# A change to a kernel

A Trainium2 kernel in raw Bass. Each change is traced through the code before it is run; then its result is given, and at the end why.

## The inputs

From the reference program:

~~~python
D_MODEL = 1024
BATCH = 1
SEQ = 2048
DEPTH = 1
RET_HEADS = 4
RET_DK = 128
RET_DV = 128
RET_WIDTH = RET_HEADS * RET_DV
RET_CHUNK = 128
ATT_HEADS = 8
ATT_KV_HEADS = 2
ATT_HEAD_DIM = 64
ATT_WIDTH = ATT_HEADS * ATT_HEAD_DIM
ATT_KV_WIDTH = ATT_KV_HEADS * ATT_HEAD_DIM
WINDOW = 128
ATT_BLOCK = 128
D_MIX = RET_WIDTH + ATT_WIDTH
SPLIT_SIZES = (RET_HEADS * RET_DK, RET_HEADS * RET_DK, RET_WIDTH, RET_WIDTH,
               ATT_WIDTH, ATT_KV_WIDTH, ATT_KV_WIDTH, ATT_WIDTH)
IN_COLS = sum(SPLIT_SIZES)
EPS = 1e-6
NEG_BIG = -1e30
kernel_name = "hymba_retention_swa_sink_sandwich"
_drawn_inputs = setup_inputs
def setup_inputs(seed: int = 0) -> dict:
    key = jax.random.key(seed)
    ks = jax.random.split(key, 7)
    x = jax.random.normal(ks[0], (BATCH, SEQ, D_MODEL), jnp.float32)
    g_pre = 1.0 + 0.02 * jax.random.normal(ks[1], (D_MODEL,), jnp.float32)
    w_in = jax.random.normal(ks[2], (D_MODEL, IN_COLS), jnp.float32) * D_MODEL ** -0.5
    sinks = 0.5 * jax.random.normal(ks[3], (ATT_HEADS,), jnp.float32)
    w_out = jax.random.normal(ks[4], (D_MIX, D_MODEL), jnp.float32) * D_MIX ** -0.5
    g_post = 1.0 + 0.02 * jax.random.normal(ks[5], (D_MODEL,), jnp.float32)
    return {"x": x, "g_pre": g_pre, "w_in": w_in, "sinks": sinks,
            "w_out": w_out, "g_post": g_post}
def setup_inputs(seed=0):
    import zlib
    import numpy as np
    out = dict(_drawn_inputs(seed))
    spreads = {}
    factors = {'sinks': 3.831, 'g_post': 3.816}
    for name, (base, spread) in spreads.items():
        noise = np.random.default_rng([zlib.crc32(name.encode()), seed]).standard_normal(out[name].shape)
        drawn = base * np.exp(spread * noise) if base else spread * noise
        out[name] = __import__('jax').numpy.asarray(drawn.astype(out[name].dtype))
    for name, factor in factors.items():
        out[name] = (out[name] * factor).astype(out[name].dtype)
    return out
~~~

## The kernel

This version passes the check below. Parts that the changes do not touch are left out, as marked.

~~~python
from contextlib import ExitStack
import concourse.bass as bass
from concourse import mybir
F32 = mybir.dt.float32
F32R = mybir.dt.float32r
BF16 = mybir.dt.bfloat16
ALU = mybir.AluOpType
ACT = mybir.ActivationFunctionType
P = 128
SEQ = 2048
DM = 1024
KT = DM // P
SEC = 512
# ... lines 14 to 16 left out
PER_SEC = SEC // P
TILES = SEQ // P
EPS = 1e-6
NEG = -1e30
KEYS = 2 * P
COL = {"rq": 0, "rk": 512, "rv": 1024, "rg": 1536, "aq": 2048, "ak": 2560, "av": 2688, "ag": 2816}
A_UNITS = [("aq", 0), ("rg", 0), ("ag", 0), ("aq", 1), ("rg", 1), ("ag", 1)]
B_UNITS = [("rk", 0), ("rv", 0), ("rq", 0), ("rk", 1), ("rv", 1), ("rq", 1)]
K_UNITS = [("ak", 0), ("av", 0), ("ak", 1), ("av", 1)]
GROUPS = {"A": ["aq", "rg", "ag"], "B": ["rk", "rv", "rq"], "K": ["ak", "av"]}
HALF_GROUPS = 3 + 2 + 6 * HEADS - 3
HALF_UNITS = 2 * HALF_GROUPS
IN_GROUPS = 2 * HALF_GROUPS
# ... lines 30 to 37 left out
class Phase:
    def __init__(self, kind, t, j):
# ... lines 40 to 43 left out
        first = isinstance(j, int) and j == 0 and kind == "B"
# ... lines 45 to 50 left out
    def raw(self, g):
# ... lines 52 to 54 left out
def nth(p, sec):
    return 2 * p + sec + 1
def hybrid_layer(nc, x, g_pre, w_in, sinks, w_out, g_post, consts, mix, out):
    ctx = ExitStack()
    with ctx:
        def sb(name, shape, dt=F32):
            return ctx.enter_context(nc.sbuf_tensor(name, shape, dt))
        def sem(name):
            return ctx.enter_context(nc.semaphore(name))
        cst = sb("cst", [P, C_ALL])
        ident = sb("ident", [P, P])
        gain = sb("gain", [P, DM])
        sink_all = sb("sink_all", [P, 2, HEADS])
# ... lines 68 to 74 stand in the diff
        rq_t = sb("rq_t", [P, HALF])
        aq_t = sb("aq_t", [P, HALF])
        gate = {"rg": sb("rgate", [P, HALF]), "ag": sb("agate", [P, HALF])}
# ... lines 78 to 103 left out
        xss = sb("xss", [P, 2, 2])
        xz = sb("xz", [P, 2])
        xr = sb("xr", [P, 2])
        credit = sb("credit", [P, 4])
        ticket = sb("ticket", [P, 1])
        proj = [ctx.enter_context(nc.psum_tensor(f"proj{i}", [P, SEC], F32)) for i in range(2)]
        ps_a, ps_b, ps_c, ps_d, ps_e, ps_f = [
            ctx.enter_context(nc.psum_tensor(f"ps_{i}", [P, SEC], F32)) for i in "abcdef"]
        const_in = sem("const_in")
# ... lines 113 to 119 stand in the diff
        x_normed = sem("x_normed")
        x_turned = sem("x_turned")
        x_hi = sem("x_hi")
        x_lo = sem("x_lo")
        raw_in = [sem(f"raw_in{i}") for i in range(2)]
# ... lines 125 to 130 stand in the diff
        gated = {k: sem(f"gated_{k}") for k in ("rg", "ag")}
        v_turned = sem("v_turned")
        v_kept = sem("v_kept")
# ... lines 134 to 149 left out
        combined = {k: sem(f"combined_{k}") for k in ("rg", "ag")}
        stored = {k: [sem(f"stored_{k}{i}") for i in range(2)] for k in ("rg", "ag")}
# ... lines 152 to 161 left out
        oatt_scaled = sem("oatt_scaled")
        att_turned = sem("att_turned")
# ... lines 164 to 176 stand in the diff
        w_out_v = w_out.rearrange("(k p) c -> p k c", p=P)
        w_out_pair = w_out[4 * P:, :].rearrange("(h k q) c -> h q k c", h=2, k=HEADS)
        n_tok = {"rg": 0, "ag": HEADS}
        def hbuf(t, sec):
            return (2 * t + sec) % 3
# ... lines 182 to 190 stand in the diff
            def load_w(ph, g):
                kind, j, b = ph.groups[g], ph.j, ph.raw(g)
                if not (isinstance(ph.w, int) and ph.w + g < 2):
                    sp.wait_ge(w_ready, ph.w + g - 1)
                dst = wraw[:, b, :, :]
                if kind in ("aq", "ag"):
                    for h in range(2):
                        src = w_in_v[:, :, bass.ds(COL[kind] + 256 * h + 64 * j, 64)]
                        sp.dma_start(dst[:, :, 64 * h:64 * h + 64], src).then_inc(raw_in[b], 16)
                else:
                    col = COL[kind] if kind in ("ak", "av") else COL[kind] + P * j
                    for h in (1, 0):
# ... lines 203 to 211 stand in the diff
                dst = mix[tile:tile + PER_SEC, :, bass.ds(n_tok[kind] + j, 1), :]
                sp.dma_start(dst.rearrange("i p g n -> p (i g) n"),
                             gate[kind][:, SEC * sec:SEC * (sec + 1)].rearrange("p (i n) -> p i n", n=P)
# ... lines 215 to 221 stand in the diff
                    sp.dma_start(wraw[64 * h:64 * h + 64, b, 4:8, :],
                                 w_out_pair[h, :, :, cols]).then_inc(wout_in[b], 16)
            first = Phase("B", 0, 0)
# ... lines 225 to 244 stand in the diff
                nxt = Phase("A", t, 0)
                for g in range(3):
                    load_w(nxt, g)
                with sp.Fori(0, HEADS - 1) as j:
# ... lines 249 to 255 left out
                    load_w(nxt, 0)
                    load_w(nxt, 1)
                    store("ag", t, j, 0)
                    load_w(nxt, 2)
# ... lines 260 to 271 stand in the diff
            def load_mix(i):
                if i >= 2:
                    sp.wait_ge(mix_ready, i - 1)
                else:
# ... lines 276 to 316 stand in the diff
        def _(pool):
            nc.gpsimd.memset(minus_half[:, :], -0.5).then_inc(halves_made, 1)
            nc.gpsimd.memset(ident[:, :], 0.0).then_inc(ident_made, 1)
# ... lines 320 to 322 left out
            def split_group(ph, g, used):
                s, b = ph.slot(g), ph.raw(g)
                pool.wait_ge(raw_in[b], 32 * ((ph.w0 + g) // 2 + 1) + 16 * (ph.w - ph.w0))
                if used is not None:
                    pool.wait_ge(unit_done, used)
                nc.gpsimd.tensor_tensor(ticket[:, :], minus_half[:, 0:1], minus_half[:, 0:1], ALU.mult)
                nc.gpsimd.tensor_copy(wslot[:, s, 0, :, :], wraw[:, b, :, :]).then_inc(w_hi, 1)
# ... lines 330 to 335 stand in the diff
                                        minus_half[:, 0:1], ALU.pow).then_inc(x_rs, 1)
            def ret_power(p, sec):
                pool.wait_ge(var_ready, nth(p, sec))
                cs = slice(PER_SEC * sec, PER_SEC * (sec + 1))
                nc.gpsimd.tensor_tensor(rvar[:, cs], zvar[:, cs], minus_half[:, :],
# ... lines 341 to 354 stand in the diff
                for g in range(2):
# ... lines 356 to 361 stand in the diff
                    cur, nxt = Phase("A", t, j), Phase("B", t, j + 1)
                    ret_power(cur.p, 0)
                    split_group(nxt, 0, cur.group_used(0))
                    ret_power(cur.p, 1)
                    split_group(nxt, 1, cur.group_used(1))
                    split_group(nxt, 2, cur.group_used(2))
                    cur, nxt = nxt, Phase("A", t, j + 1)
                    for g in range(3):
# ... lines 370 to 432 stand in the diff
                kind, sec = units[u]
                g = ph.groups.index(kind)
                if half == 0:
                    if bank_free is not None:
                        pe.wait_ge(*bank_free)
                    if sec == 0:
                        pe.wait_ge(w_ready, ph.w + g + 1)
                w, h = ph.slot(g), hbuf(ph.t, sec)
                bank = proj[u % 2]
                for k in range(4 * half, 4 * half + 4):
                    for wp, hp in ((0, 0), (0, 1), (1, 0)):
                        last = nc.tensor.matmul(bank[:, :], wslot[:, w, wp, k, :], big[:, h, hp, k, :],
                                                start=(k == 0 and wp + hp == 0), stop=(k == KT - 1 and wp == 1))
                if half == 1:
                    last.then_inc(unit_done, 1)
            def evacuated(kind, sec, p):
                return (gated if kind in gated else copied)[kind], nth(p, sec)
# ... lines 450 to 513 left out
            def att_steps(p, t, s):
                if 0 <= s - 4 < CHUNKS:
                    att_turn_o(p, s - 4)
                if 0 <= s - 3 < CHUNKS:
                    att_sum(p, t, s - 3)
                if 0 <= s - 2 < CHUNKS:
                    att_turn_p(p, t, s - 2)
                if s < CHUNKS:
                    att_score(p, t, s)
# ... lines 523 to 559 left out
            def turn_v(t, sec):
                pe.wait_ge(copied["av"], nth(t, sec))
                if sec == 1:
                    pe.wait_ge(v_kept, nth(t, 0))
                for b in range(PER_SEC):
                    at = SEC * sec + P * b
                    last = nc.tensor.transpose(ps_f[:, P * b:P * (b + 1)], aq_t[:, at:at + P], ident[:, :])
                last.then_inc(v_turned, 1)
# ... lines 568 to 574 stand in the diff
                    unit_half(ph, K_UNITS, s, free)
                pe.wait_ge(copied["ak"], nth(t, 1))
# ... lines 577 to 580 left out
            for t in range(2):
                phase_b(t, 0, 0, None if t == 0 else 3)
                phase_k(t)
# ... lines 584 to 630 stand in the diff
                act.wait_ge(unit_done, ph.u + u + 1)
                if kind in ("rg", "ag"):
                    act.wait_ge(stored[kind][sec], 16 * ph.p + 16)
                    nc.scalar.activation(gate[kind][:, cols], bank[:, :], ACT.Tanh,
                                         scale=0.5).then_inc(tanh_done[kind], 1)
                    return
                dst = {"rk": rk_t, "rv": rv_t, "rq": rq_t, "aq": aq_t, "av": aq_t, "ak": ak_t}[kind]
                if kind == "ak":
                    cols = slice(P + SEC * sec, P + SEC * (sec + 1))
                if kind == "aq":
                    nc.scalar.activation(dst[:, cols], bank[:, :], ACT.Copy,
                                         scale=0.125).then_inc(copied[kind], 1)
                else:
                    nc.scalar.copy(dst[:, cols], bank[:, :]).then_inc(copied[kind], 1)
# ... lines 645 to 649 left out
            def att_exp(p, t, b):
                act.wait_ge(max_ready, CHUNKS * p + b + 1)
                lo = P if t == 0 and b == 0 else 0
                for h in range(2):
                    s = score[:, b % 2, h, lo:KEYS + 1]
                    last = nc.scalar.activation(s, s, ACT.Exp, bias=ntop[:, b % 2, h:h + 1],
                                                accum_out=esum[:, b % 4, h:h + 1])
                last.then_inc(exp_done, 1)
            def att_copy_p(p, t, b):
                act.wait_ge(p_turned, CHUNKS * p + b + 1)
                lo = 1 if t == 0 and b == 0 else 0
# ... lines 661 to 663 left out
            def att_steps(p, t, s):
                if 0 <= s - 2 < CHUNKS:
# ... lines 666 to 672 stand in the diff
                    if s >= 2 and s % 2 == 0:
                        evacuate(ph, A_UNITS, s // 2 - 1)
                    if s < CHUNKS:
# ... lines 676 to 685 stand in the diff
                for s in range(12):
                    if s >= 2 and s % 2 == 0:
                        evacuate(ph, B_UNITS, s // 2 - 1)
                    if att_p is not None:
                        att_steps(att_p, att_t, s)
                    elif s < 4:
# ... lines 692 to 697 stand in the diff
                nc.scalar.copy(av_n[:, 1 + PER_SEC * sec:1 + PER_SEC * (sec + 1), :],
                               ps_f[:, :].rearrange("p (b n) -> p b n", n=P)).then_inc(v_kept, 1)
            def phase_k(t):
                ph = Phase("K", t, 0)
                if t == 1:
# ... lines 703 to 753 stand in the diff
                nc.vector.memset(credit[:, i:i + 1], 0.0).then_inc(stored[k][sec], 16)
            def x_norm(i):
                b = i % 2
                dve.wait_ge(x_squared, i + 1)
                if i >= 2:
                    dve.wait_ge(x_rs, i - 1)
# ... lines 760 to 770 stand in the diff
                                            bank[:, :].rearrange("p (k n) -> p k n", n=P),
                                            big[:, b, 0, ks, at:at + P], ALU.subtract).then_inc(x_lo, 1)
            def make_gate(kind, p, sec):
                g = gate[kind][:, SEC * sec:SEC * (sec + 1)]
                bank = proj[A_UNITS.index((kind, sec)) % 2]
                dve.wait_ge(tanh_done[kind], nth(p, sec))
                nc.vector.scalar_tensor_tensor(out=g, in0=g, scalar=1.0, in1=bank[:, :], op0=ALU.add,
                                               op1=ALU.mult).then_inc(gated[kind], 1)
            def combine(kind, p, sec):
                g = gate[kind][:, SEC * sec:SEC * (sec + 1)]
                if kind == "rg":
                    dve.wait_ge(ret_turned, nth(p, sec))
# ... lines 783 to 824 left out
            def att_bias(p, t, b):
                dve.wait_ge(att_scored, CHUNKS * p + b + 1)
                lo = P if t == 0 and b == 0 else 0
                par = b % 2
                nc.vector.tensor_copy(score[:, par, :, KEYS], sink[:, :])
                for h, bank in ((0, ps_a), (1, ps_b)):
                    last = nc.vector.tensor_tensor_reduce(score[:, par, h, lo:KEYS], bank[:, lo:KEYS],
# ... lines 832 to 837 left out
            def att_scale(p, b):
# ... lines 839 to 843 left out
                nc.vector.scalar_tensor_tensor(
# ... lines 845 to 847 left out
                    op0=ALU.mult, op1=ALU.mult).then_inc(oatt_scaled, 1)
            def att_start(p, j):
# ... lines 850 to 852 left out
                for h in range(2):
                    nc.vector.tensor_scalar(bias[:, h, :], cst[:, C_DIST:C_DIST + KEYS],
                                            cb[:, H_SLOPE + h:H_SLOPE + h + 1], None,
                                            ALU.mult).then_inc(bias_made, 1)
                dve.wait_ge(bias_made, 2 * p + 2)
            def att_steps(p, t, s):
                if s == 8:
                    combine("ag", p, 0)
                if 0 <= s - 3 < CHUNKS:
# ... lines 862 to 868 stand in the diff
                load_state(t, j, p)
                dve.wait_ge(ret_consts, p + 1)
                for s in range(12):
                    if s == 4:
                        make_gate("rg", p, 0)
                    if s == 6:
# ... lines 875 to 882 stand in the diff
                        ret_mask(p, s)
                    if 0 <= s - 1 < CHUNKS:
                        ret_stats(p, s - 1)
                    if s == 4:
                        ret_var(p, 0)
                    if s == 6:
                        ret_norm(p, 0)
                    if s == 8:
                        ret_var(p, 1)
                        dve.wait_ge(state_ready, (CHUNKS + 1) * (p + 1))
                        combine("rg", p, 0)
# ... lines 894 to 954 stand in the diff
    i = np.arange(P)
# ... lines 956 to 969 left out
def kernel(x, g_pre, w_in, sinks, w_out, g_post):
# ... lines 971 to 979 left out
    mix = nc.dram_tensor("mix", (TILES, P, 2 * HEADS, P), F32, kind="Internal").ap()
# ... lines 981 to 984 left out
~~~

## The check

Each version is built for the chip and then run in the instruction-level simulator with its race detector on. The run must end, and the outputs must be finite and agree with the reference within bounds. A version can fail by a data race, a semaphore race, a deadlock, NaN or inf, wrong values, a read of memory that it has not written, or a refusal by the build. The simulator fills memory that was never written with NaN and refuses most reads of bytes that still belong to an earlier tile. The race detector takes semaphore waits and drains, with what follows from them, as order. Queue order serves between TensorE's matmuls and transposes, except in the row-tile case below; on another engine it does not order a compute instruction's write after an earlier compute instruction's read, whatever the distance. It also counts as data races, when nothing orders them, two engines on one PSUM bank and 32-partition quadrant, reads included; two matmuls from different row tiles of one tiling mode into one bank and quadrant; and two Pool instructions in which different Q7 cores both read or both write the same 16 partitions, the cores being counted from each operand's start partition. A wait on an engine's compute instruction covers its earlier compute instructions. Most reads of SBUF or PSUM bytes last written under another tensor's name are refused, padding included.

## Change 1, to the kernel above

~~~diff
--- before.py
+++ after.py
@@ -68,7 +68,7 @@
         big = sb("big", [P, 3, 2, KT, SEC], F32R)
         wslot = sb("wslot", [P, 3, 2, KT, P], F32R)
         wraw = sb("wraw", [P, 2, KT, P])
-        xt = sb("xt", [P, 2, DM])
+        xt = sb("xt", [P, 4, DM])
         junk = sb("junk", [P, DM], BF16)
         rk_t = sb("rk_t", [P, HALF])
         rv_t = sb("rv_t", [P, HALF])
@@ -113,7 +113,7 @@
         gain_in = sem("gain_in")
         ident_made = sem("ident_made")
         halves_made = sem("halves_made")
-        x_in = [sem(f"x_in{i}") for i in range(2)]
+        x_in = [sem(f"x_in{i}") for i in range(4)]
         x_squared = sem("x_squared")
         x_var = sem("x_var")
         x_rs = sem("x_rs")
@@ -125,6 +125,7 @@
         wout_in = [sem(f"wout_in{i}") for i in range(2)]
         w_hi = sem("w_hi")
         w_ready = sem("w_ready")
+        w_out_ready = sem("w_out_ready")
         unit_done = sem("unit_done")
         copied = {k: sem(f"copied_{k}") for k in ("rk", "rv", "rq", "aq", "ak", "av")}
         tanh_done = {k: sem(f"tanh_{k}") for k in ("rg", "ag")}
@@ -164,13 +165,13 @@
         mix_in = [sem(f"mix_in{i}") for i in range(2)]
         mix_hi = sem("mix_hi")
         mix_ready = sem("mix_ready")
-        res_in = [sem(f"res_in{i}") for i in range(2)]
+        res_in = [sem(f"res_in{i}") for i in range(4)]
         out_done = sem("out_done")
+        out_squared = sem("out_squared")
         out_copied = sem("out_copied")
         out_ms = sem("out_ms")
         out_var = sem("out_var")
         out_rs = sem("out_rs")
-        out_scaled = sem("out_scaled")
         out_added = sem("out_added")
         out_stored = [sem(f"out_stored{i}") for i in range(2)]
         w_in_v = w_in.rearrange("(k p) c -> p k c", p=P)
@@ -182,9 +183,18 @@
         mix_raw = [rk_t[:, :], rv_t[:, :]]
         out_sb = [rq_t[:, :], o_ret[:, :, :].rearrange("p c d -> p (c d)")]
         def mix_split(i, part):
-            return big[:, 2, part, :, 2 * P * (i % 2):2 * P * (i % 2) + P]
+            return big[:, 2, part, :, P * (i % 4):P * (i % 4) + P]
         def w_out_at(c):
             return 1 if c == 0 else 0
+        def w_out_parts(q):
+            cols = slice(P * (q % 4), P * (q % 4) + P)
+            return [big[:, w_out_at(q // 4), part, :, cols] for part in range(2)]
+        def x_banks(i):
+            return (ps_c, ps_d) if i < 12 and i % 2 == 0 else (ps_e, ps_f)
+        out_units = [(0, 0), (1, 0), (0, 1), (1, 1)] + [(i, c) for i in range(2, TILES) for c in range(2)]
+        out_banks = [proj[0], proj[1], ps_f]
+        def tile_done(i):
+            return out_units.index((i, 1)) + 1
         block = ctx.enter_context(nc.Block())
         @block.sync
         def _(sp):
@@ -203,9 +213,9 @@
                         src = w_in_v[:, 4 * h:4 * h + 4, bass.ds(col, P)]
                         sp.dma_start(dst[:, 4 * h:4 * h + 4, :], src).then_inc(raw_in[b], 16)
             def load_x(i):
-                if i >= 2:
-                    sp.wait_ge(x_turned, i - 1)
-                sp.dma_start(xt[:, i % 2, :], x[i * P:(i + 1) * P, :]).then_inc(x_in[i % 2], 16)
+                if i >= 4:
+                    sp.wait_ge(x_turned, i - 3)
+                sp.dma_start(xt[:, i % 4, :], x[i * P:(i + 1) * P, :]).then_inc(x_in[i % 4], 16)
             def store(kind, t, j, sec):
                 sp.wait_ge(combined[kind], nth(4 * t + j, sec))
                 tile = PER_SEC * (2 * t + sec)
@@ -215,7 +225,10 @@
                              ).then_inc(stored[kind][sec], 16)
             def load_w_out(q):
                 b = (IN_GROUPS + q) % 2
-                sp.wait_ge(w_ready, IN_GROUPS + q - 1)
+                if q < 6:
+                    sp.wait_ge(w_ready, IN_GROUPS + q - 1)
+                else:
+                    sp.wait_ge(w_out_ready, q - 5)
                 cols = slice(q * P, (q + 1) * P)
                 sp.dma_start(wraw[:, b, 0:4, :], w_out_v[:, 0:4, cols]).then_inc(wout_in[b], 16)
                 for h in range(2):
@@ -225,20 +238,28 @@
             load_x(0)
             sp.dma_start(gain[:, :], g_pre.partition_broadcast(P)).then_inc(gain_in, 16)
             load_x(1)
+            load_x(2)
+            load_w(first, 0)
+            load_x(3)
+            load_w(first, 1)
+            load_x(4)
+            load_x(5)
+            load_x(6)
             sp.dma_start(cst[:, :], consts).then_inc(const_in, 16)
             sp.dma_start(sink_all[:, :, :].rearrange("p a b -> p (a b)"),
                          sinks.partition_broadcast(P)).then_inc(const_in, 16)
-            load_w(first, 0)
-            load_w(first, 1)
-            load_x(2)
-            load_x(3)
             load_w(first, 2)
-            for i in range(4, 8):
-                load_x(i)
+            load_x(7)
             for t in range(2):
                 nxt = Phase("K", t, 0)
+                if t == 0:
+                    for i in range(8, 12):
+                        load_x(i)
                 load_w(nxt, 0)
                 load_w(nxt, 1)
+                if t == 0:
+                    for i in range(12, 16):
+                        load_x(i)
                 if t == 1:
                     store("ag", 0, 3, 0)
                     store("ag", 0, 3, 1)
@@ -260,12 +281,8 @@
                     store("ag", t, j, 1)
                 if t == 0:
                     nxt = Phase("B", 1, 0)
-                    for i in range(8, 12):
-                        load_x(i)
                     load_w(nxt, 0)
                     load_w(nxt, 1)
-                    for i in range(12, 16):
-                        load_x(i)
                     store("rg", 0, 3, 0)
                     load_w(nxt, 2)
                     store("rg", 0, 3, 1)
@@ -276,41 +293,44 @@
                     sp.wait_ge(ret_summed, 8 * CHUNKS)
                 sp.dma_start(mix_raw[i % 2].rearrange("p (g n) -> p g n", n=P),
                              mix[i, :, :, :]).then_inc(mix_in[i % 2], 16)
-                if i >= 2:
-                    sp.wait_ge(out_added, i - 1)
+            def load_res(i):
+                if i >= 4:
+                    sp.wait_ge(out_added, i - 3)
                 else:
                     sp.wait_ge(x_turned, TILES)
-                sp.dma_start(xt[:, i % 2, :], x[i * P:(i + 1) * P, :]).then_inc(res_in[i % 2], 16)
+                sp.dma_start(xt[:, i % 4, :], x[i * P:(i + 1) * P, :]).then_inc(res_in[i % 4], 16)
             def store_out(i):
                 sp.wait_ge(out_added, i + 1)
                 sp.dma_start(out[i * P:(i + 1) * P, :], out_sb[i % 2]).then_inc(out_stored[i % 2], 16)
             sp.wait_ge(x_normed, TILES)
             sp.dma_start(gain[:, :], g_post.partition_broadcast(P)).then_inc(gain_in, 16)
-            for q in range(4):
+            for q in range(6):
                 load_w_out(q)
+            for i in range(3):
+                load_res(i)
             store("rg", 1, 3, 0)
-            load_w_out(4)
-            load_w_out(5)
-            store("rg", 1, 3, 1)
             for sec in range(2):
                 for k in ("rg", "ag"):
                     sp.wait_ge(stored[k][sec], 16 * (HEADS + 1))
             load_mix(0)
             load_mix(1)
+            store("rg", 1, 3, 1)
             load_w_out(6)
             load_w_out(7)
-            store("ag", 1, 3, 0)
             load_mix(2)
-            store("ag", 1, 3, 1)
             load_mix(3)
             for i in range(TILES):
-                if i >= 2 and i + 2 < TILES:
-                    if i + 2 == TILES // 2:
+                if i + 4 < TILES:
+                    if i + 4 == TILES // 2:
                         for sec in range(2):
                             for k in ("rg", "ag"):
                                 sp.wait_ge(stored[k][sec], 16 * (2 * HEADS + 1))
-                    load_mix(i + 2)
+                    load_mix(i + 4)
                 store_out(i)
+                if i + 3 < TILES:
+                    load_res(i + 3)
+                if i in (1, 2):
+                    store("ag", 1, 3, i - 1)
             for i in range(2):
                 sp.wait_ge(out_stored[i], 16 * TILES // 2)
         @block.gpsimd
@@ -330,6 +350,10 @@
                 pool.wait_ge(w_hi, ph.w + g + 1)
                 nc.gpsimd.tensor_tensor(wslot[:, s, 1, :, :], wraw[:, b, :, :], wslot[:, s, 0, :, :],
                                         ALU.subtract).then_inc(w_ready, 1)
+            def split_low(sem_in, count, dst, w):
+                pool.wait_ge(sem_in, count)
+                pool.wait_ge(w_hi, w + 1)
+                nc.gpsimd.tensor_tensor(dst[1], wraw[:, w % 2, :, :], dst[0], ALU.subtract).then_inc(w_ready, 1)
             def x_power(i):
                 pool.wait_ge(x_var, i + 1)
                 nc.gpsimd.tensor_tensor(xr[:, i % 2:i % 2 + 1], xz[:, i % 2:i % 2 + 1],
@@ -341,14 +365,13 @@
                                         ALU.pow).then_inc(rvar_ready, 1)
             pool.wait_ge(halves_made, 1)
             first = Phase("B", 0, 0)
-            x_power(0)
-            x_power(1)
-            split_group(first, 0, None)
-            x_power(2)
-            split_group(first, 1, None)
-            x_power(3)
-            split_group(first, 2, None)
-            for i in range(4, 8):
+            for i in range(4):
+                x_power(i)
+            for g in range(3):
+                split_low(raw_in[g % 2], 32 * (g // 2 + 1),
+                          (wslot[:, g, 0, :, :], wslot[:, g, 1, :, :]), g)
+                x_power(4 + g)
+            for i in range(7, 12):
                 x_power(i)
             for t in range(2):
                 cur, nxt = Phase("B", t, 0), Phase("K", t, 0)
@@ -356,6 +379,9 @@
                     split_group(nxt, g, cur.group_used(g))
                 cur, nxt = nxt, Phase("A", t, 0)
                 split_group(nxt, 0, cur.u)
+                if t == 0:
+                    for i in range(12, 16):
+                        x_power(i)
                 split_group(nxt, 1, cur.group_used(0))
                 split_group(nxt, 2, cur.group_used(1))
                 with pool.Fori(0, HEADS - 1) as j:
@@ -370,63 +396,40 @@
                         split_group(nxt, g, cur.group_used(g))
                 if t == 0:
                     cur, nxt = Phase("A", 0, 3), Phase("B", 1, 0)
-                    for i in range(8, 13):
-                        x_power(i)
                     ret_power(3, 0)
-                    x_power(13)
-                    x_power(14)
-                    x_power(15)
                     split_group(nxt, 0, cur.group_used(0))
                     ret_power(3, 1)
                     split_group(nxt, 1, cur.group_used(1))
                     split_group(nxt, 2, cur.group_used(2))
-            def split_w_out(q):
-                b, w, c = (IN_GROUPS + q) % 2, IN_GROUPS + q, q // 4
-                cols = slice(P * (q % 4), P * (q % 4) + P)
-                pool.wait_ge(wout_in[b], 48 * (q // 2 + 1))
-                if c == 1:
-                    pool.wait_ge(unit_done, 2 * HALF_UNITS)
-                nc.gpsimd.tensor_copy(big[:, w_out_at(c), 0, :, cols], wraw[:, b, :, :]).then_inc(w_hi, 1)
-                pool.wait_ge(w_hi, w + 1)
-                nc.gpsimd.tensor_tensor(big[:, w_out_at(c), 1, :, cols], wraw[:, b, :, :],
-                                        big[:, w_out_at(c), 0, :, cols], ALU.subtract).then_inc(w_ready, 1)
-            def split_mix(i):
-                pool.wait_ge(mix_in[i % 2], 16 * (i // 2 + 1))
-                if i >= 2:
-                    pool.wait_ge(out_done, 2 * (i - 2) + 2)
-                else:
-                    pool.wait_ge(unit_done, 2 * HALF_UNITS - 3)
-                raw = mix_raw[i % 2].rearrange("p (g n) -> p g n", n=P)
-                nc.gpsimd.tensor_copy(mix_split(i, 0), raw).then_inc(mix_hi, 1)
+            def split_mix_low(i):
                 pool.wait_ge(mix_hi, i + 1)
-                nc.gpsimd.tensor_tensor(mix_split(i, 1), raw, mix_split(i, 0),
-                                        ALU.subtract).then_inc(mix_ready, 1)
+                nc.gpsimd.tensor_tensor(mix_split(i, 1), mix_raw[i % 2].rearrange("p (g n) -> p g n", n=P),
+                                        mix_split(i, 0), ALU.subtract).then_inc(mix_ready, 1)
             def out_power(i):
                 pool.wait_ge(out_var, i + 1)
                 nc.gpsimd.tensor_tensor(xr[:, i % 2:i % 2 + 1], xz[:, i % 2:i % 2 + 1],
                                         minus_half[:, 0:1], ALU.pow).then_inc(out_rs, 1)
             for q in range(4):
-                split_w_out(q)
-            ret_power(7, 0)
-            ret_power(7, 1)
-            split_mix(0)
-            split_mix(1)
-            for q in range(4, 8):
-                split_w_out(q)
+                split_low(wout_in[(IN_GROUPS + q) % 2], 48 * (q // 2 + 1), w_out_parts(q), IN_GROUPS + q)
+                if q in (1, 3):
+                    ret_power(7, q // 2)
+            for i in range(4):
+                split_mix_low(i)
             for i in range(TILES):
                 out_power(i)
-                if i + 2 < TILES:
-                    split_mix(i + 2)
+                if i + 4 < TILES:
+                    split_mix_low(i + 4)
         @block.tensor
         def _(pe):
             def turn_x(i):
                 pe.wait_ge(x_normed, i + 1)
-                if i >= 1:
+                if i >= 12:
                     pe.wait_ge(x_lo, 2 * i)
+                elif i >= 2:
+                    pe.wait_ge(x_lo, 2 * (i - 1))
                 for k in range(KT):
-                    bank = ps_e if k < 4 else ps_f
-                    last = nc.tensor.transpose(bank[:, P * (k % 4):P * (k % 4) + P],
-                                               xt[:, i % 2, P * k:P * (k + 1)], ident[:, :])
+                    last = nc.tensor.transpose(x_banks(i)[k // 4][:, P * (k % 4):P * (k % 4) + P],
+                                               xt[:, i % 4, P * k:P * (k + 1)], ident[:, :])
                 last.then_inc(x_turned, 1)
             def unit_half(ph, units, s, bank_free):
                 u, half = divmod(s, 2)
@@ -568,7 +571,11 @@
             def phase_k(t):
                 ph = Phase("K", t, 0)
                 for s in range(8):
+                    if t == 0 and s < 4:
+                        turn_x(8 + s)
                     if s == 5:
+                        if t == 0:
+                            pe.wait_ge(x_lo, 24)
                         turn_v(t, 0)
                     u = s // 2
                     free = evacuated(*K_UNITS[u - 2], t) if u >= 2 else evacuated(*B_UNITS[4 + u], ph.p)
@@ -584,47 +591,73 @@
                 with pe.Fori(0, HEADS - 1) as j:
                     phase_a(t, j, {})
                     phase_b(t, j + 1, t, 4 * t + j)
-                phase_a(t, 3, {1: 8, 2: 9, 3: 10, 4: 11, 6: 12, 7: 13, 8: 14, 9: 15} if t == 0 else {})
-            def out_quarter(i, q):
-                c, half = divmod(q, 2)
-                if q == 0:
-                    pe.wait_ge(mix_ready, i + 1)
+                phase_a(t, 3, {6: 12, 7: 13, 8: 14, 9: 15} if t == 0 else {})
+            def out_half(n, half):
+                i, c = out_units[n]
+                bank = out_banks[n % 3]
                 if half == 0:
-                    if i == 0:
-                        pe.wait_ge(*evacuated(*A_UNITS[4 + c], 7))
-                        pe.wait_ge(w_ready, IN_GROUPS + 4 * (c + 1))
+                    if c == 0:
+                        pe.wait_ge(mix_ready, i + 1)
+                    if n < 2:
+                        pe.wait_ge(*evacuated(*A_UNITS[4 + n], 7))
+                    elif n == 2:
+                        pe.wait_ge(v_kept, nth(1, 1))
                     else:
-                        pe.wait_ge(out_copied, 2 * (i - 1) + c + 1)
+                        pe.wait_ge(out_copied, n - 2)
+                    if n == 0:
+                        pe.wait_ge(w_ready, IN_GROUPS + 4)
+                    if n == 2:
+                        pe.wait_ge(w_out_ready, 4)
                 for k in range(4 * half, 4 * half + 4):
                     for mp, wp in ((0, 0), (0, 1), (1, 0)):
-                        last = nc.tensor.matmul(proj[c][:, :], mix_split(i, mp)[:, k, :],
+                        last = nc.tensor.matmul(bank[:, :], mix_split(i, mp)[:, k, :],
                                                 big[:, w_out_at(c), wp, k, :],
                                                 start=(k == 0 and mp + wp == 0), stop=(k == KT - 1 and mp == 1))
                 if half == 1:
                     last.then_inc(out_done, 1)
-            for i in range(TILES):
-                for q in range(4):
-                    if 4 * i + q < 12:
-                        att_steps(7, 1, 4 * i + q)
-                    out_quarter(i, q)
+            for n in range(2 * TILES):
+                for half in range(2):
+                    if 2 * n + half < 12:
+                        att_steps(7, 1, 2 * n + half)
+                    out_half(n, half)
         @block.scalar
         def _(act):
             def x_square(i):
-                act.wait_ge(x_in[i % 2], 16 * (i // 2 + 1))
+                act.wait_ge(x_in[i % 4], 16 * (i // 4 + 1))
                 if i >= 2:
                     act.wait_ge(x_var, i - 1)
                 if i >= 1:
                     act.wait_ge(x_squared, i)
-                nc.scalar.activation(junk[:, :], xt[:, i % 2, :], ACT.Square,
+                nc.scalar.activation(junk[:, :], xt[:, i % 4, :], ACT.Square,
                                      accum_out=xss[:, i % 2, 0:1]).then_inc(x_squared, 1)
             def x_high(i):
                 b, at = (i // PER_SEC) % 3, P * (i % PER_SEC)
                 act.wait_ge(x_turned, i + 1)
                 if i == 12:
                     act.wait_ge(unit_done, Phase("A", 0, 3).u + 3)
-                for h, bank in ((0, ps_e), (1, ps_f)):
+                for h, bank in enumerate(x_banks(i)):
                     nc.scalar.copy(big[:, b, 0, 4 * h:4 * h + 4, at:at + P],
                                    bank[:, :].rearrange("p (k n) -> p k n", n=P)).then_inc(x_hi, 1)
+            def split_high(w, sem_in, count, dst):
+                act.wait_ge(sem_in, count)
+                nc.scalar.copy(dst[0], wraw[:, w % 2, :, :]).then_inc(w_hi, 1)
+            def first_high(g):
+                split_high(g, raw_in[g % 2], 32 * (g // 2 + 1), [wslot[:, g, 0, :, :]])
+            def w_out_high(q):
+                w = IN_GROUPS + q
+                if q == 4:
+                    act.wait_ge(unit_done, 2 * HALF_UNITS)
+                if q >= 4:
+                    act.wait_ge(w_hi, w)
+                split_high(w, wout_in[w % 2], 48 * (q // 2 + 1), w_out_parts(q))
+            def mix_high(i):
+                act.wait_ge(mix_in[i % 2], 16 * (i // 2 + 1))
+                if i >= 4:
+                    act.wait_ge(out_done, tile_done(i - 4))
+                elif i == 0:
+                    act.wait_ge(unit_done, 2 * HALF_UNITS - 3)
+                nc.scalar.copy(mix_split(i, 0), mix_raw[i % 2].rearrange("p (g n) -> p g n", n=P)
+                               ).then_inc(mix_hi, 1)
             def evacuate(ph, units, u):
                 kind, sec = units[u]
                 bank, cols = proj[u % 2], slice(SEC * sec, SEC * (sec + 1))
@@ -666,7 +699,7 @@
                     att_copy_p(p, t, s - 2)
                 if s < CHUNKS:
                     att_exp(p, t, s)
-            def phase_a(t, j, x_pre, x_main):
+            def phase_a(t, j, extra):
                 ph = Phase("A", t, j)
                 nc.scalar.copy(cz[:, 0:1], cst[:, bass.ds(C_HEAD + H_ZETA + N_HEAD * j, 1)]).then_inc(zeta_here, 1)
                 for s in range(12):
@@ -676,10 +709,8 @@
                         if s == 0:
                             act.wait_ge(zeta_here, ph.p + 1)
                         ret_copies(ph.p, s)
-                    if s in x_main:
-                        x_high(x_main[s])
-                    for i in x_pre.get(s, ()):
-                        x_square(i)
+                    for step, i in extra.get(s, ()):
+                        step(i)
                 evacuate(ph, A_UNITS, 5)
             def phase_b(t, j, att_t, att_p):
                 ph = Phase("B", t, j)
@@ -692,6 +723,10 @@
                         x_high(4 + s)
                         if 6 + s < 8:
                             x_square(6 + s)
+                        if s == 1:
+                            first_high(2)
+                    if att_p is None and 3 <= s < 7:
+                        x_square(5 + s)
                 evacuate(ph, B_UNITS, 5)
             def keep_v(t, sec):
                 act.wait_ge(v_turned, nth(t, sec))
@@ -703,51 +738,64 @@
                     act.wait_ge(att_summed, 4 * CHUNKS)
                     nc.scalar.copy(ak_t[:, 0:P], ak_t[:, CHUNKS * P:(CHUNKS + 1) * P])
                     nc.scalar.copy(av_n[:, 0, :], av_n[:, CHUNKS, :])
-                evacuate(ph, K_UNITS, 0)
-                evacuate(ph, K_UNITS, 1)
-                keep_v(t, 0)
-                evacuate(ph, K_UNITS, 2)
+                for s in range(8):
+                    if s >= 2 and s % 2 == 0:
+                        evacuate(ph, K_UNITS, s // 2 - 1)
+                    if s == 5:
+                        keep_v(t, 0)
+                    if t == 0:
+                        if s < 4:
+                            x_high(8 + s)
+                        if 2 <= s < 6:
+                            x_square(10 + s)
                 evacuate(ph, K_UNITS, 3)
                 keep_v(t, 1)
-            act.wait_ge(const_in, 32)
             x_square(0)
             x_square(1)
             for i in range(4):
                 x_high(i)
                 x_square(i + 2)
+                if i in (1, 3):
+                    first_high(i // 2)
+            act.wait_ge(const_in, 32)
             for t in range(2):
                 phase_b(t, 0, 0, None if t == 0 else 3)
                 phase_k(t)
                 with act.Fori(0, HEADS - 1) as j:
-                    phase_a(t, j, {}, {})
+                    phase_a(t, j, {})
                     phase_b(t, j + 1, t, 4 * t + j)
                 if t == 0:
-                    phase_a(0, 3, {0: (8, 9), 1: (10,), 2: (11,), 3: (12,), 4: (13,), 6: (14,), 7: (15,)},
-                            {1: 8, 2: 9, 3: 10, 4: 11, 6: 12, 7: 13, 8: 14, 9: 15})
+                    phase_a(0, 3, {6: [(x_high, 12)], 7: [(x_high, 13)], 8: [(x_high, 14)], 9: [(x_high, 15)]})
                 else:
-                    phase_a(1, 3, {}, {})
-            def out_copy(i, c):
-                act.wait_ge(out_done, 2 * i + c + 1)
+                    phase_a(1, 3, {1: [(w_out_high, 0)], 2: [(w_out_high, 1)], 4: [(w_out_high, 2)],
+                                   5: [(w_out_high, 3)], 10: [(mix_high, 0)], 11: [(mix_high, 1)]})
+            def out_square(n):
+                i, c = out_units[n]
+                act.wait_ge(out_done, n + 1)
                 if i >= 2 and c == 0:
-                    act.wait_ge(out_stored[i % 2], 16 * (i // 2))
                     act.wait_ge(out_ms, i - 1)
-                if 2 * i + c >= 1:
-                    act.wait_ge(out_copied, 2 * i + c)
+                if n >= 1:
+                    act.wait_ge(out_squared, n)
                 else:
                     act.wait_ge(x_squared, TILES)
-                nc.scalar.copy(out_sb[i % 2][:, SEC * c:SEC * (c + 1)], proj[c][:, :])
-                nc.scalar.activation(junk[:, 0:SEC], proj[c][:, :], ACT.Square,
-                                     accum_out=xss[:, i % 2, c:c + 1]).then_inc(out_copied, 1)
-            for i in range(TILES):
-                for q in range(4):
-                    s = 4 * i + q
-                    if q == 2:
-                        out_copy(i, 0)
-                    if q == 0 and i >= 1:
-                        out_copy(i - 1, 1)
+                nc.scalar.activation(junk[:, 0:SEC], out_banks[n % 3][:, :], ACT.Square,
+                                     accum_out=xss[:, i % 2, c:c + 1]).then_inc(out_squared, 1)
+            w_out_high(4)
+            w_out_high(5)
+            for n in range(2 * TILES):
+                for half in range(2):
+                    s = 2 * n + half
+                    if half == 0 and n >= 1:
+                        out_square(n - 1)
                     if s < 12:
                         att_steps(7, 1, s)
-            out_copy(TILES - 1, 1)
+                    if s in (1, 2):
+                        w_out_high(5 + s)
+                    if s in (3, 5):
+                        mix_high((s + 1) // 2)
+                    if half == 1 and n >= 4 and n % 2 == 0 and n // 2 + 2 < TILES:
+                        mix_high(n // 2 + 2)
+            out_square(2 * TILES - 1)
         @block.vector
         def _(dve):
             for i, (k, sec) in enumerate((k, sec) for k in ("rg", "ag") for sec in range(2)):
@@ -760,11 +808,12 @@
                 nc.vector.tensor_scalar(xz[:, b:b + 1], xss[:, b, 0:1], 1.0 / DM, EPS, ALU.mult,
                                         ALU.add).then_inc(x_var, 1)
                 dve.wait_ge(x_rs, i + 1)
-                nc.vector.scalar_tensor_tensor(out=xt[:, b, :], in0=xt[:, b, :], scalar=xr[:, b:b + 1],
-                                               in1=gain[:, :], op0=ALU.mult, op1=ALU.mult).then_inc(x_normed, 1)
+                nc.vector.scalar_tensor_tensor(out=xt[:, i % 4, :], in0=xt[:, i % 4, :],
+                                               scalar=xr[:, b:b + 1], in1=gain[:, :], op0=ALU.mult,
+                                               op1=ALU.mult).then_inc(x_normed, 1)
             def x_low(i):
                 b, at = (i // PER_SEC) % 3, P * (i % PER_SEC)
-                for h, bank in ((0, ps_e), (1, ps_f)):
+                for h, bank in enumerate(x_banks(i)):
                     ks = slice(4 * h, 4 * h + 4)
                     dve.wait_ge(x_hi, 2 * i + h + 1)
                     nc.vector.tensor_tensor(big[:, b, 1, ks, at:at + P],
@@ -862,7 +911,7 @@
                     att_scale(p, s - 3)
                 if s < CHUNKS:
                     att_bias(p, t, s)
-            def phase_a(t, j, x_pre, x_main):
+            def phase_a(t, j, x_tiles):
                 ph = Phase("A", t, j)
                 p = ph.p
                 nc.vector.tensor_copy(ca[:, :], cst[:, bass.ds(C_HEAD + N_HEAD * j, N_HEAD)]).then_inc(ret_consts, 1)
@@ -875,8 +924,8 @@
                         make_gate("ag", p, 0)
                     if s == 10:
                         make_gate("rg", p, 1)
-                    if s in x_main:
-                        x_low(x_main[s])
+                    if s in x_tiles:
+                        x_low(x_tiles[s])
                     if 0 <= s - 1 < CHUNKS:
                         ret_state(p, s - 1)
                     if s < CHUNKS:
@@ -894,61 +943,84 @@
                         nc.vector.tensor_copy(state_all[:, bass.ds(j, 1), :], state[:, :]).then_inc(state_saved, 1)
                     if s == 10:
                         ret_norm(p, 1)
-                    for i in x_pre.get(s, ()):
-                        x_norm(i)
                 make_gate("ag", p, 1)
                 combine("rg", p, 1)
             def phase_b(t, j, att_t, att_p, att_j):
                 if att_p is None:
-                    for s in range(4):
-                        x_low(4 + s)
-                        if 6 + s < 8:
-                            x_norm(6 + s)
+                    for i in range(4, 8):
+                        x_low(i)
+                        if i + 2 < 8:
+                            x_norm(i + 2)
+                    for i in range(8, 12):
+                        x_norm(i)
+                    for i in range(8, 12):
+                        x_low(i)
+                    for i in range(12, 16):
+                        x_norm(i)
                     return
                 att_start(att_p, att_j)
                 for s in range(12):
                     att_steps(att_p, att_t, s)
                 combine("ag", att_p, 1)
             dve.wait_ge(gain_in, 16)
-            dve.wait_ge(const_in, 32)
             x_norm(0)
             x_norm(1)
             for i in range(4):
                 x_low(i)
                 x_norm(i + 2)
+            dve.wait_ge(const_in, 32)
             for t in range(2):
                 phase_b(t, 0, 0, None if t == 0 else 3, 3)
                 with dve.Fori(0, HEADS - 1) as j:
-                    phase_a(t, j, {}, {})
+                    phase_a(t, j, {})
                     phase_b(t, j + 1, t, 4 * t + j, j)
-                if t == 0:
-                    phase_a(0, 3, {0: (8, 9), 1: (10,), 2: (11,), 3: (12,), 4: (13,), 6: (14,), 7: (15,)},
-                            {1: 8, 2: 9, 3: 10, 4: 11, 6: 12, 7: 13, 8: 14, 9: 15})
-                else:
-                    phase_a(1, 3, {}, {})
+                phase_a(t, 3, {6: 12, 7: 13, 8: 14, 9: 15} if t == 0 else {})
+            def w_out_low(q):
+                w = IN_GROUPS + q
+                hi, lo = w_out_parts(q)
+                dve.wait_ge(w_hi, w + 1)
+                nc.vector.tensor_tensor(lo, wraw[:, w % 2, :, :], hi, ALU.subtract).then_inc(w_out_ready, 1)
+            def out_gain(n):
+                i, c = out_units[n]
+                cols = slice(SEC * c, SEC * (c + 1))
+                dve.wait_ge(out_squared, n + 1)
+                if i >= 2 and c == 0:
+                    dve.wait_ge(out_stored[i % 2], 16 * (i // 2))
+                nc.vector.tensor_tensor(out_sb[i % 2][:, cols], out_banks[n % 3][:, :], gain[:, cols],
+                                        ALU.mult).then_inc(out_copied, 1)
             def out_finish(i):
                 b, o = i % 2, out_sb[i % 2]
-                dve.wait_ge(out_copied, 2 * i + 2)
+                n = tile_done(i) - 1
+                dve.wait_ge(out_squared, n + 1)
                 nc.vector.tensor_tensor(xss[:, b, 0:1], xss[:, b, 0:1], xss[:, b, 1:2],
                                         ALU.add).then_inc(out_ms, 1)
                 dve.wait_ge(out_ms, i + 1)
                 nc.vector.tensor_scalar(xz[:, b:b + 1], xss[:, b, 0:1], 1.0 / DM, EPS, ALU.mult,
                                         ALU.add).then_inc(out_var, 1)
+                out_gain(n)
                 dve.wait_ge(out_rs, i + 1)
-                nc.vector.scalar_tensor_tensor(out=o, in0=o, scalar=xr[:, b:b + 1], in1=gain[:, :],
-                                               op0=ALU.mult, op1=ALU.mult).then_inc(out_scaled, 1)
-                dve.wait_ge(out_scaled, i + 1)
-                dve.wait_ge(res_in[b], 16 * (i // 2 + 1))
-                nc.vector.tensor_tensor(o, o, xt[:, b, :], ALU.add).then_inc(out_added, 1)
+                dve.wait_ge(out_copied, n + 1)
+                dve.wait_ge(res_in[i % 4], 16 * (i // 4 + 1))
+                nc.vector.scalar_tensor_tensor(out=o, in0=o, scalar=xr[:, b:b + 1], in1=xt[:, i % 4, :],
+                                               op0=ALU.mult, op1=ALU.add).then_inc(out_added, 1)
+            def out_unit(n):
+                if out_units[n][1] == 1:
+                    out_finish(out_units[n][0])
+                else:
+                    out_gain(n)
+            w_out_low(4)
+            w_out_low(5)
             dve.wait_ge(gain_in, 32)
             att_start(7, 3)
             for s in range(12):
-                if s in (6, 10):
-                    out_finish(s // 4 - 1)
+                if s >= 2 and s % 2 == 0:
+                    out_unit(s // 2 - 1)
                 att_steps(7, 1, s)
+                if s in (1, 2):
+                    w_out_low(5 + s)
             combine("ag", 7, 1)
-            for i in range(2, TILES):
-                out_finish(i)
+            for n in range(5, 2 * TILES):
+                out_unit(n)
 def shape_constants():
     import numpy as np
     c = np.zeros((P, C_ALL), np.float64)
~~~

### Trace

1. Inventory in diff order.
 - xt and x_in go from 2 to 4 slots.
 - w_out_ready and out_squared are new, out_scaled goes, res_in gets 4.
 - mix_split takes 4 slots of 128 columns in big[:, 2]. x_banks alternates ps_c/ps_d with ps_e/ps_f. out_banks adds ps_f. out_units reorders the first two tiles.
 - SP: x, w_out, residual, mix and store issue is reordered.
 - Pool: the high copies leave; split_low, split_mix_low and out_power remain.
 - PE: turn_x(8..11) moves to phase K; out_half replaces out_quarter.
 - ACT: first_high, w_out_high, mix_high and out_square are added.
 - DVE: x work moves, and w_out_low, out_gain and out_unit are new.

2. Are the x slots safe? load_x(4) waits x_turned 1 and writes slot 0, which turn_x(0) has read. load_x(15) waits x_turned 12 and takes slot 3, last used by tile 11. x_square(4) waits x_in[0] at 32. Tile i's load needs tile i-4 turned, and that needs x_in of tile i-4, so two loads never share one semaphore in flight. Closed.

3. Are the x banks safe? turn_x(2) waits x_lo 2, so tile 0 has left ps_c/ps_d. turn_x(11) waits x_lo 20, so tile 9 is out of ps_e/ps_f. In K(0), `pe.wait_ge(x_lo, 24)` stands before turn_v writes ps_f at s = 5. turn_x(12) waits x_lo 24. Each x_low waits x_hi, so ACT and DVE do not meet in a bank. These close.

4. Are the w_out writes ordered? q = 0..3 go to big[:, 1], whose last reader is t = 0, sec 1; ACT has since waited on later unit_done values. q = 4 waits `unit_done, 2 * HALF_UNITS` before writing big[:, 0]. Low halves wait for w_hi. The raw slot for q = 6 is reloaded after w_out_ready 1, for q = 7 after 2. PE needs w_ready IN_GROUPS + 4 and w_out_ready 4. Nothing open.

5. Is ps_f free for out unit 2? Its wait is v_kept nth(1, 1), the last printed ps_f reader. turn_v(1, 0) writes ps_f with no wait on combine("ag", 3, 1), so the printed code points to attention not using it. Unit 3 reuses proj[0] on out_copied 1, and out_gain(0) had waited out_squared 1, which covers ACT's read. Unit 31 reuses its bank on out_copied 29. Closed as far as printed.

6. Are mix slots and DRAM reads ordered? mix_high(4) waits out_done tile_done(0) = 3, mix_high(15) waits tile_done(11) = 24. load_mix(i) waits mix_ready i-1, freeing the raw slot. Tiles 8 and up wait stored at 16 * 9 when i = 4, after store("ag", 1, 3, 0) and (…, 1) were issued at i = 1 and 2. Ordered.

7. Do the tail's engine orders interlock? The early steps run as follows.
 - s = 2: ACT squares unit 0; DVE out_unit(0) is a gain.
 - s = 3 and 5: ACT does mix_high(2) and (3).
 - s = 4: DVE out_unit(1) is a gain.
 - s = 6: DVE out_unit(2) is out_finish(0), waiting out_rs 1.
 Pool reaches out_power(0) after split_mix_low(0..3), which needs mix_hi 4. ACT supplies that at s = 5 without anything later from DVE. Tile 0 passes.

8. The same question at s = 8, tile 1. DVE calls `out_unit(s // 2 - 1)` = out_unit(3). out_units[3] = (1, 1), so this is out_finish(1), and it stops at `dve.wait_ge(out_rs, i + 1)`, value 2. Only after that does DVE run att_steps(7, 1, 8), which holds att_scale(7, 5).

9. Who raises out_rs to 2? Pool's out_power(1). Pool's loop is `out_power(i)` then `split_mix_low(i + 4)`, so at i = 0 split_mix_low(4) stands before out_power(1). It waits `mix_hi, 5`. The fifth mix_hi is ACT's mix_high(4). The call is `if half == 1 and n >= 4 and n % 2 == 0`, first true at n = 4, half = 1, s = 9, after `att_steps(7, 1, s)` in that iteration.

10. What does ACT's att_steps(7, 1, 9) need? s - 2 = 7 < 8, so it calls att_copy_p(7, 1, 7), which waits `p_turned, CHUNKS * p + b + 1` = 64. PE's att_turn_p for chunk 7 gives that, in PE's att_steps at s = 9. There the printed order is att_turn_o(7, 5), att_sum(6), att_turn_p(7).

11. Can PE pass att_turn_o(7, 5)? It transposes chunk 5's scaled output, written by DVE's att_scale(5), which increments oatt_scaled. The body of att_turn_o is left out, but the data it reads comes only from that scale, and a wait on it is what cross-engine order requires. att_scale(5) sits in DVE step s = 8, behind out_finish(1).

12. The ring closes: DVE out_finish(1) at s = 8 waits for Pool out_power(1); Pool is in split_mix_low(4) waiting for ACT mix_high(4); ACT is in att_copy_p(7) waiting for PE att_turn_p(7); PE is in att_turn_o(5) waiting for DVE att_scale(5). Could ACT be earlier in its list? No, the queue runs in program order, and the Trainium skill's PSUM page calls the ScalarE, VectorE and GpSimdE queues strict FIFO. PE's matmuls also keep program order.

13. Could CHUNKS make this vanish? att_scored counts CHUNKS per head over 1024 columns in 128 blocks, so CHUNKS is 8, matching 12 steps with lag 4. In the old order Pool's split_mix(2) waited for mix_in and out_done, not for ACT at a later attention step, and out_finish(1) stood at s = 10, so the ring was absent.

14. Weighing: x slots, banks, w_out and mix ordering close on printed waits. The ring in step 12 depends on program order, not timing, so every schedule meets it during the output tail, before any output comparison. The one unseen link is the wait inside att_turn_o, which its data need implies. The forecast is a hang with the four engines waiting on each other.

Verdict before the run: it deadlocks (chance of passing: 6 in 100).

### Result

The version failed with a semaphore race.

~~~text
SemaphoreRace: Activation (I-4956) increments semaphore 119:w_hi from 52 to 53 and is not ordered after Pool (I-852)'s wait for it >= 52, which can be met by Pool (I-848) (incremented it to 52) and also by this update: on hardware the wait may pass after either.
~~~

## Trying a fix

The message sets Activation's increment of w_hi from 52 to 53 against Pool's wait for 52. IN_GROUPS is 52, so Pool's last split_group raises w_hi to 52 and waits for it, while w_out_high(0) on ACT supplies 53. ACT's only lead-in is wout_in; load_w_out(0) waits for w_ready 51, so nothing orders ACT after Pool's 52nd high copy. Moving the high copy to ACT set this off. ACT must wait for w_hi 52 before its first w_out copy; q 1 to 3 then follow in ACT's own order, and w_out_high already holds such a wait for q >= 4. Step 12's ring rests on printed program order, apart from the likely wait in att_turn_o, so mix_high(4) also moves ahead of att_steps(7, 1, 9).

~~~diff
--- before.py
+++ after.py
@@ -648,5 +648,5 @@
                 if q == 4:
                     act.wait_ge(unit_done, 2 * HALF_UNITS)
-                if q >= 4:
+                if q == 0 or q >= 4:
                     act.wait_ge(w_hi, w)
                 split_high(w, wout_in[w % 2], 48 * (q // 2 + 1), w_out_parts(q))
@@ -788,4 +788,6 @@
                     if half == 0 and n >= 1:
                         out_square(n - 1)
+                    if half == 1 and n >= 4 and n % 2 == 0 and n // 2 + 2 < TILES:
+                        mix_high(n // 2 + 2)
                     if s < 12:
                         att_steps(7, 1, s)
@@ -794,6 +796,4 @@
                     if s in (3, 5):
                         mix_high((s + 1) // 2)
-                    if half == 1 and n >= 4 and n % 2 == 0 and n // 2 + 2 < TILES:
-                        mix_high(n // 2 + 2)
             out_square(2 * TILES - 1)
         @block.vector
~~~

ACT's increment to 53 now follows Pool's increment to 52, which Pool's wait counted. The new wait adds no ring, since Pool's group 51 needs only earlier work. mix_high(4) needs out_done 3 and load_mix(4), both reachable before DVE's step 8 ends, so out_power(1) can run. The remaining risk is a bank or buffer conflict in left-out lines, ps_f above all, which the first message may have hidden. Chance of passing: 72 in 100.

The patched version deadlocked.

~~~text
DeadlockException: Deadlock detected!
simulate(): machine quiescent with 44 timeline(s) still parked — deadlock:
  core 0 I-3625: parked on DeviceAcquire { device: Engine { engine: PE, component: WAIT_STAGE }, role: OTHER, parts: DeviceParts { mask: 65535, mode: 0 } }
  core 0 I-3625: parked on SemWait { wait: SyncWait { sync_type: semaphore, id: 152, ant_name: Some("combined_ag"), wait_mode: sem_ge_imm, wait_value: Some(15), wait_reg: None }, receive_overhead_ns: 29 }
  core 0 I-3627: parked on DeviceAcquire { device: Engine { engine: PE, component: WAIT_STAGE }, role: OTHER, parts: DeviceParts { mask: 65535, mode: 0 } }
  core 0 I-3628: parked on DeviceAcquire { device: Engine { engine: PE, component: WAIT_STAGE }, role: OTHER, parts: DeviceParts { mask: 65535, mode: 0 } }
[cut]
~~~

### A second try, on top of the first

The w_hi race is gone and the ring behind it shows; the first patch fell short there. The printed part of the message, which is cut, has PE's wait stage held by a wait for combined_ag 15, that is nth(7, 0). It is likely att_turn_o(7, 4), at PE's s = 8. DVE raises it in combine("ag", 7, 0), also s = 8, behind out_finish(1) and its out_rs 2. Pool's out_power(1) stands behind split_mix_low(4), so behind mix_hi 5. ACT's mix_high(4) at s = 9 follows att_steps(7, 1, 8), whose att_copy_p(6) needs PE's att_turn_p(6), queued behind that wait. The ring thus closes one step before the moved mix_high. Pool must run out_power(1) before split_mix_low(4), which removes the link whatever step ACT has reached.

~~~diff
--- before.py
+++ after.py
@@ -418,6 +418,6 @@
             for i in range(TILES):
                 out_power(i)
-                if i + 4 < TILES:
-                    split_mix_low(i + 4)
+                if 1 <= i < TILES - 3:
+                    split_mix_low(i + 3)
         @block.tensor
         def _(pe):
~~~

Pool now runs out_power(0), out_power(1), split_mix_low(4), out_power(2), and ends the splits with tile 15 at i = 12. DVE can finish tile 1 after ACT's out_square(3), so combine and att_scale(5) follow. load_mix(i + 4) needs mix_ready i + 3, which is raised before out_power(i) for i >= 1 and before the loop for i = 0, so no new ring appears. Conflicts in left-out lines, on ps_f for instance, remain the risk. Chance of passing: 80 in 100.

The patched version passed the check.

The last run confirms the Pool reorder together with `if q == 0 or q >= 4`, in the simulator and not on a chip. It cures both faults. The moved `mix_high(4)` is likely spare; no run tested it alone. The wait for q >= 4 adds only ACT's own increments to what the wait at q == 0 already counted, so it is likely spare too. "Pool's 52nd high copy" is false: `first_high` made three of the 52. What `att_turn_o` waits for was inferred, since its body is left out.

## Why change 1 failed

The settled rule is that an increment which a wait for at least a count did not count, but by which that wait can also be met, must be ordered after that wait, or after the increments that it counted. Before the change Pool made every `w_hi` increment, each after its previous wait. The new wait orders ACT after the counted increments.

For the hang the rule is that engines which run their lists in order stop together when their waits form a ring, whatever the timing. Before the change Pool split the mix itself and waited for nothing from ACT's later attention steps.

On a chip the wait can pass early, as the message says. Whether data suffers is unclear: each Q7 core reads back its own partitions, and the Trainium skill's GPSIMD page warns only about partitions that a different core wrote.

The trace in hindsight. Step 4 went wrong for the race. It said "Low halves wait for w_hi" and "Nothing open", having checked the buffers but not who increments `w_hi`. `.then_inc(w_hi, 1)` in both `split_group` and `split_high` showed two producers. Step 1's "Pool: the high copies leave" holds only for the first three groups, w_out and mix. Step 14 repeated the error when it counted w_out ordering as closed, and it ranked the hang first although the race lies in the last phase A, ahead of the output tail.

The deadlock forecast in steps 8 to 12 was borne out once the race was gone: the first try's run hung. The printed part of that message shows only PE's stop; the stops of the other three engines are read off the code. Steps 8 and 9 name the deciding link, `out_power(1)` behind `split_mix_low(4)`. Steps 11 and 12 put PE's stop at `att_turn_o` for chunk 5, but PE already stops on `combined_ag` at 15, which DVE raises behind the same `out_finish(1)`. Step 12 was also wrong that ACT could not be earlier in its list: by the code it already stops in `att_copy_p` for chunk 6. Step 14 called the wait on the scaled output the one unseen link and missed this one. The first try cut the ring at ACT's s = 9, where step 12 placed it, and so fell a step short.

To carry over. When a change moves the increments of a running counter from one engine to another, check at the handover that the new engine's first increment is ordered after the old engine's last wait on that counter, or after the increments which that wait counted, not merely after its own data arrives. When a trace finds a ring, cut it at a link that does not depend on where the other engines stop.
